# A change to a kernel

A Trainium2 kernel in raw Bass. Each change is traced through the code before it is run; then its result is given, and at the end why.

## The inputs

From the reference program:

~~~python
D_MODEL = 1024
BATCH = 1
SEQ = 256
DEPTH = 2
D_FF = 2816
FFN_HALF = 0.5
DN_HEAD_DIM = 128
DN_HEADS = D_MODEL // 128
DN_WIDTH = DN_HEADS * DN_HEAD_DIM
DN_CONV = 4
DN_CHUNK = 64
SB_HEAD_DIM = 128
SB_HEADS = D_MODEL // 128
SB_WIDTH = SB_HEADS * SB_HEAD_DIM
SB_BLOCK = 128
IN_SIZES = (3 * DN_WIDTH, DN_WIDTH, DN_HEADS, DN_HEADS, SB_WIDTH, SB_WIDTH, SB_WIDTH, D_MODEL, D_MODEL)
N_IN = 4 * DN_WIDTH + 2 * DN_HEADS + 3 * SB_WIDTH + 2 * D_MODEL
RMS_EPS = 1e-6
L2_EPS = 1e-6
HEAD_DIM = 64
MLA_HEADS = 6
MLA_NOPE = 64
MLA_ROPE = 32
MLA_V = 64
MLA_Q_RANK = 256
MLA_KV_RANK = 128
ROPE_THETA = 10000.0
MLA_Q_BLOCK = 128
MOBA_HEADS = 6
MOBA_BLOCK = 256
MOBA_TOPK = 3
MOBA_Q_CHUNK = 32
DIL_PATTERNS = ((128, 1), (512, 4), (2048, 16))
DIL_GROUP_HEADS = 4
DIL_HEADS = DIL_GROUP_HEADS * len(DIL_PATTERNS)
N_ALIBI = DIL_HEADS + MOBA_HEADS
N_BRANCHES = 3
NORM_EPS = 1e-6
NEG_INF = -1e30
MLA_IN = MLA_Q_RANK + MLA_KV_RANK + MLA_ROPE
MLA_OUT = MLA_HEADS * MLA_V
def setup_inputs(seed=0):
    out = dict(first_inputs(seed))
    for name, value in second_inputs(seed + 1).items():
        if name != "x":
            out[name + "_2"] = value
    return out
def setup_inputs(seed=0):
    import zlib
    import numpy as np
    out = dict(_drawn_inputs(seed))
    spreads = {}
    factors = {'ffn1_norm_2': 8.0,
     'mix_norm_2': 8.0,
     'q_norm_2': 8.0,
     'kv_norm_2': 8.0,
     'ffn2_norm_2': 8.0,
     'final_norm_2': 5.171}
    for name, (base, spread) in spreads.items():
        noise = np.random.default_rng([zlib.crc32(name.encode()), seed]).standard_normal(out[name].shape)
        drawn = base * np.exp(spread * noise) if base else spread * noise
        out[name] = jnp.asarray(drawn.astype(out[name].dtype))
    for name, factor in factors.items():
        out[name] = (out[name] * factor).astype(out[name].dtype)
    return out
~~~

## The kernel

This version passes the check below. Parts that the changes do not touch are left out, as marked.

~~~python
from contextlib import ExitStack
import numpy as np
import concourse.bass as bass
from concourse import mybir
F32 = mybir.dt.float32
F32R = mybir.dt.float32r
ACT = mybir.ActivationFunctionType
ALU = mybir.AluOpType
AX = mybir.AxisListType
ds = bass.ds
P = 128
D = 1024
KC = D // P
# ... lines 14 to 16 left out
LAYERS = 2
UNITS = F // 256
ITEM = 2048
RING = 3
# ... lines 21 to 90 left out
START = RING
class Phase:
    def __init__(self, base, loads, items, before):
        self.base, self.loads, self.items, self.before = base, list(loads), items, before
    def freed(self, j):
        if not isinstance(j, int) or j >= RING:
            return self.base + (j - 2 + START)
        former = max(i for i in range(self.before) if i % RING == j)
        return self.base + (former + 1 - self.before + START)
# ... lines 100 to 105 left out
def plan(first, second):
    out = []
    base0, loads0 = 0, [0] * RING
    for lists in (first, second):
        base, loads, phases = 0, [0] * RING, []
        for k, items in enumerate(lists):
            phases.append(Phase(base, loads, items, len(lists[k - 1])))
            loads, base = phases[-1].after(), base + len(items)
        out.append((phases, base, loads, base0, loads0))
        base0 += LAYERS * base
        loads0 = [a + LAYERS * b for a, b in zip(loads0, loads)]
    return out
def in_layer(block_plan, k, layer):
    phases, n, loads, base0, loads0 = block_plan
    p = phases[k]
    return Phase(layer * n + (base0 + p.base), [layer * loads[s] + (loads0[s] + p.loads[s]) for s in range(RING)],
                 p.items, p.before)
# ... lines 123 to 127 left out
def build(nc, a, consts_dram, out_dram):
    where = const_table()[1]
    ncol = max(b for _, b in where.values())
    with ExitStack() as ctx:
# ... lines 132 to 145 left out
        dta = put("dt_alog", [LAYERS, 2, HEADS])
        spare = put("spare", [START])
# ... lines 148 to 152 left out
        xn_hi = put("xn_hi", [KC, T], F32R)
        xn_lo = put("xn_lo", [KC, T], F32R)
# ... lines 155 to 167 left out
        bank = [ctx.enter_context(nc.psum_tensor(f"bank{b}", [P, 512], F32)) for b in range(8)]
        pair = [b[:, :].rearrange("p (c t) -> p c t", c=2) for b in bank]
# ... lines 170 to 178 left out
        s_lo = sem("item_lo")
        s_used = sem("item_used")
# ... lines 181 to 201 left out
        plans = plan(first, second)
        LAST = len(first) - 1
        blocks = DEV_BLOCKS
        def norm_index(block, layer, k):
            per = LAST if LAST > 1 else 2
            return layer * per + (LAYERS * per * block + k)
        def ffn_index(block, layer, k):
            return layer * 2 + (LAYERS * 2 * block + k)
# ... lines 210 to 221 left out
        def bring(sp, slot, dst, src, free=None):
            sp.lower_val(src.offset * 4)
            if free is not None:
                sp.wait_ge(s_lo, free)
            sp.dma_start(dst, src).then_inc(loaded[slot], 16)
        def split_hi(act, p, j):
            slot, n = j % RING, width(p.items[j][0])
            act.wait_ge(loaded[slot], p.loaded(j))
            act.wait_ge(s_used, p.freed(j))
            act.activation(w_hi[slot][:, 0:n], raw[slot][:, 0:n], ACT.Copy).then_inc(s_hi, 1)
        def split_lo(dve, p, j):
            slot, n = j % RING, width(p.items[j][0])
            dve.wait_ge(s_hi, p.base + (j + 1))
            dve.tensor_tensor(w_lo[slot][:, 0:n], raw[slot][:, 0:n], w_hi[slot][:, 0:n].bitcast(F32),
                              ALU.subtract).then_inc(s_lo, 1)
# ... lines 237 to 240 left out
        def first_item(pe, p, q):
            pe.wait_ge(s_lo, p.base + (1 + START))
            hi, lo = slot_view(w_hi[0], KC, 256), slot_view(w_lo[0], KC, 256)
            for kc in range(KC):
                pe.wait_ge(s_xlo, q * KC + (kc + 1))
                for c in range(2):
                    mm = product(pe, pair[first_bank_of[p.items[0][0]]][:, c, :], hi[:, kc, P * c:P * c + P], lo[:, kc, P * c:P * c + P],
                                 xn_hi[:, kc, :], xn_lo[:, kc, :], kc == 0 and c == 0, kc == KC - 1, True)
            mm.then_inc(s_used, 1)
# ... lines 250 to 257 left out
        def by_tiles(pe, p, j, out, in_hi, in_lo, ready, count):
            slot = j % RING
            pe.wait_ge(s_lo, p.base + (j + 1 + START))
            hi, lo = slot_view(w_hi[slot], KC, 256), slot_view(w_lo[slot], KC, 256)
            for kc in range(KC):
                if kc % 2 == 0:
                    pe.wait_ge(ready, count + (kc // 2 + 1))
                for c in range(2):
                    mm = product(pe, out[:, c, :], hi[:, kc, P * c:P * c + P], lo[:, kc, P * c:P * c + P],
                                 in_hi[:, kc, :], in_lo[:, kc, :], kc == 0 and c == 0, kc == KC - 1, True)
            mm.then_inc(s_used, 1)
# ... lines 269 to 276 left out
        def norm_act(act, p, q):
            split_hi(act, p, 0)
            split_hi(act, p, 1)
# ... lines 280 to 283 left out
            for kc in range(KC):
                act.wait_ge(s_xn, q * KC + (kc + 1))
                act.activation(xn_hi[:, kc, :], work[:, kc, :], ACT.Copy).then_inc(s_xhi, 1)
            split_hi(act, p, 2)
# ... lines 288 to 301 left out
        def norm_scale(dve, q):
            dve.wait_ge(s_root, q + 1)
            dve.reciprocal(rstd[:, :], root[:, :])
            dve.drain()
            dve.tensor_tensor(diag[:, :, :], over(ident, NT), bc(rstd[:, :], P), ALU.mult).then_inc(s_diag, 1)
            dve.wait_ge(s_ss, q * 2 + 2)
        def norm_tile(dve, q, gain, kc):
            dve.scalar_tensor_tensor(out=work[:, kc, :], in0=x[:, kc, :], scalar=vec[:, gain + kc:gain + kc + 1],
                                     in1=bank[5][:, 0:T], op0=ALU.mult, op1=ALU.mult).then_inc(s_xn, 1)
        def norm_dve(dve, p, q, gain):
            split_lo(dve, p, 0)
            norm_scale(dve, q)
            for kc in range(KC + 1):
                if kc < KC:
                    norm_tile(dve, q, gain, kc)
                if kc:
                    dve.wait_ge(s_xhi, q * KC + kc)
                    dve.tensor_tensor(xn_lo[:, kc - 1, :], work[:, kc - 1, :], xn_hi[:, kc - 1, :].bitcast(F32),
                                      ALU.subtract).then_inc(s_xlo, 1)
            split_lo(dve, p, 1)
            split_lo(dve, p, 2)
        def ffn_sp(sp, p, gate_w, gate_at, up_w, up_at, down_w):
# ... lines 324 to 335 left out
            with sp.Fori(2, UNITS, 1) as u:
                unit(u, (2, 0, 1))
            put_in(2, rows(down_w)[:, 2 * UNITS - 2:2 * UNITS, :], 2, D, FFN_ITEMS - 1)
        def ffn_pe(pe, p, q, f):
# ... lines 340 to 343 left out
            def project(j, slot, b):
                pe.wait_ge(s_lo, p.base + (j + 1 + START))
                features(pe, slot, pair[b], xn_hi, xn_lo).then_inc(s_used, 1)
            def down(j, slot, u, par, last=False):
                pe.wait_ge(s_hlo, f * UNITS + (u + 1))
                pe.wait_ge(s_lo, p.base + (j + 1 + START))
                hi, lo = slot_view(w_hi[slot], 2, D), slot_view(w_lo[slot], 2, D)
                def part(kk, m):
                    return product(pe, pair[m // 2][:, m % 2, :], hi[:, kk, P * m:P * m + P],
                                   lo[:, kk, P * m:P * m + P], hid_hi[par][:, kk, :], hid_lo[par][:, kk, :],
                                   False, last and kk == 1, True)
                if last:
                    for g in range(4):
                        for kk in range(2):
                            for m in (2 * g, 2 * g + 1):
                                mm = part(kk, m)
                        mm.then_inc(s_down if g < 3 else s_used, 1)
                else:
                    for kk in range(2):
                        for m in range(KC):
                            mm = part(kk, m)
                    mm.then_inc(s_used, 1)
# ... lines 366 to 368 left out
            with pe.Fori(1, UNITS, 2) as u:
# ... lines 370 to 376 left out
        def ffn_act(act, p, q, f):
            norm_act(act, p, q)
            def turn(u, j, par, slots):
                act.wait_ge(s_used, p.base + (j + 1 + START))
                act.activation(gate_act[:, :, :], pair[4 + 2 * par], ACT.Silu).then_inc(s_gact, 1)
# ... lines 382 to 384 left out
            def next_hi(j, slot, n_loaded):
                act.wait_ge(loaded[slot], n_loaded)
                act.wait_ge(s_used, p.freed(j))
# ... lines 388 to 400 left out
            with act.Fori(1, UNITS - 2, 2) as u:
# ... lines 402 to 405 left out
        def ffn_dve(dve, p, q, f, gain):
            def lo(j, slot):
                dve.wait_ge(s_hi, p.base + (j + 1))
                dve.tensor_tensor(w_lo[slot][:, :], raw[slot][:, :], w_hi[slot][:, :].bitcast(F32),
                                  ALU.subtract).then_inc(s_lo, 1)
            norm_dve(dve, p, q, gain)
            def unit(u, j, par, slots):
                dve.wait_ge(s_gact, f * UNITS + (u + 1))
                dve.wait_ge(s_used, p.base + (j + 2 + START))
                dve.tensor_tensor(hidden[par][:, :, :], gate_act[:, :, :], pair[5 + 2 * par], ALU.mult).then_inc(s_hid, 1)
                lo(j + 3, slots[0])
                dve.wait_ge(s_hhi, f * UNITS + (u + 1))
                dve.tensor_tensor(hid_lo[par][:, :, :], hidden[par][:, :, :], hid_hi[par][:, :, :].bitcast(F32),
                                  ALU.subtract).then_inc(s_hlo, 1)
# ... lines 420 to 422 left out
            with dve.Fori(1, UNITS - 2, 2) as u:
# ... lines 424 to 427 left out
            for b in range(4):
                if b < 3:
                    dve.wait_ge(s_down, f * 3 + (b + 1))
                else:
                    dve.wait_ge(s_used, p.base + (FFN_ITEMS + START))
                s = slice(2 * b, 2 * b + 2)
                dve.scalar_tensor_tensor(out=x[:, s, :], in0=pair[b], scalar=0.5, in1=x[:, s, :],
                                         op0=ALU.mult, op1=ALU.add).then_inc(s_x, 1)
# ... lines 436 to 555 left out
        def mixer1_proj_pe(pe, pm, q, l):
            norm_pe(pe, q)
            first_item(pe, pm, q)
            def item(j, slot, kind="feature", first=False):
                if not first:
                    pe.wait_ge(s_read, l * N1 + (j - 2))
                pe.wait_ge(s_lo, pm.base + (j + 1 + START))
                if kind == "ba":
                    mm = tokens(pe, slot, pair[slot], xn_hi, xn_lo, n=16)
                elif kind == "sbv":
                    mm = tokens(pe, slot, pair[slot], xn_hi, xn_lo)
                else:
                    mm = features(pe, slot, pair[slot], xn_hi, xn_lo)
                mm.then_inc(s_used, 1)
# ... lines 570 to 583 left out
            with pe.Fori(3, 12, 3) as j:
# ... lines 585 to 596 left out
        def mixer1_proj_act(act, pm, q, l):
# ... lines 598 to 601 left out
            for j, (kind, _) in enumerate(MIX1):
                act.wait_ge(s_used, pm.base + (j + 1 + START))
                b = pair[j % RING]
# ... lines 605 to 622 left out
                if 0 <= n < 16:
                    act.drain()
# ... lines 625 to 631 left out
                if j + 3 < N1:
                    split_hi(act, pm, j + 3)
# ... lines 634 to 637 left out
        def mixer1_proj_dve(dve, pm, q, l):
            norm_dve(dve, pm, q, V_MIX)
            for j, (kind, _) in enumerate(MIX1):
                if kind in "kqv":
# ... lines 642 to 646 left out
                    for back in range(4):
                        for c in range(2):
                            col = V_CONV + 24 * (3 - back) + tile0 + c
                            w = vec[:, col:col + 1]
                            if back == 0:
                                ins = dve.tensor_scalar(acc[:, c, :], src[:, c, :], w, None, ALU.mult)
                            else:
                                ins = dve.scalar_tensor_tensor(
                                    out=acc[:, c, back:T], in0=src[:, c, 0:T - back], scalar=w,
                                    in1=acc[:, c, back:T], op0=ALU.mult, op1=ALU.add)
                        if back < 3:
                            dve.drain()
                    ins.then_inc(s_conv, 1)
                n = j - STEP0 - 1
                if 0 <= n < 16:
                    dve.wait_ge(s_hroot, l * 16 + (n + 1))
                    dve.reciprocal(hinv[n % 2][:, :], hroot[n % 2][:, :])
                    dve.drain()
                    if n >= 2:
                        dve.wait_ge(s_hss, l * 32 + (2 * n - 2))
                    dve.tensor_tensor(hdiag[n % 2][:, :, :], over(ident, 4), bc(hinv[n % 2][:, :], P),
                                      ALU.mult).then_inc(s_hdiag, 1)
                if j >= DECAYS0 - 1:
                    decays_dve(dve, l, 0, j - DECAYS0 + 1)
                if j + 3 < N1:
                    split_lo(dve, pm, j + 3)
# ... lines 673 to 675 left out
                if 0 <= n < 16:
                    k, qq = head_pair(n)
                    row = pair[4 + n % 2]
                    dve.wait_ge(s_hss, l * 32 + (2 * n + 2))
                    if n < HEADS:
                        dve.tensor_tensor(k, k, row[:, 0, :], ALU.mult)
                        dve.scalar_tensor_tensor(out=qq, in0=qq, scalar=float(P) ** -0.5, in1=row[:, 1, :],
                                                 op0=ALU.mult, op1=ALU.mult).then_inc(s_hnorm, 1)
                    else:
                        dve.scalar_tensor_tensor(out=k, in0=k, scalar=vec[:, V_SBK:V_SBK + 1], in1=row[:, 0, :],
                                                 op0=ALU.mult, op1=ALU.mult)
                        dve.scalar_tensor_tensor(out=qq, in0=qq, scalar=vec[:, V_SBQ:V_SBQ + 1], in1=row[:, 1, :],
                                                 op0=ALU.mult, op1=ALU.mult).then_inc(s_hnorm, 1)
        def delta_gates_act(act, l):
            act.drain()
# ... lines 691 to 694 left out
            act.drain()
            act.activation(small["softp"][:, :, :], small["absy"][:, :, :], ACT.Exp, scale=-1.0)
            act.drain()
# ... lines 698 to 703 left out
        def delta_gates_dve(dve, l, step):
            if step == -3:
                dve.wait_ge(s_read, l * N1 + 13)
                dve.tensor_tensor(small["y"][:, :, :], ba[:, :, HEADS:2 * HEADS],
                                  dta[:, ds(l, 1), 0, :].to_broadcast([P, 2, HEADS]), ALU.add).then_inc(s_sm_d, 1)
            if step == 1:
                dve.wait_ge(s_sm_a, l * 2 + 1)
                dve.scalar_tensor_tensor(out=small["softp"][:, :, :], in0=small["y"][:, :, :], scalar=0.0,
                                         in1=small["absy"][:, :, :], op0=ALU.max, op1=ALU.add)
                dve.drain()
                dve.scalar_tensor_tensor(out=small["graw"][:, :, :], in0=small["softp"][:, :, :], scalar=-1.0,
                                         in1=small["alog_e"][:, 0:1, :].to_broadcast([P, 2, HEADS]),
                                         op0=ALU.mult, op1=ALU.mult).then_inc(s_sm_d, 1)
            if step == 3:
                dve.wait_ge(s_sm_p, l + 1)
                dve.tensor_copy(small["gcum"][:, :, :], bank[6][:, 0:16].rearrange("p (c h) -> p c h", c=2))
                dve.drain()
                dve.tensor_tensor(small["gend"][:, :, :], bank[6][:, 16:32].rearrange("p (c h) -> p c h", c=2),
                                  small["gcum"][:, :, :], ALU.subtract).then_inc(s_sm_d, 1)
            if step == 5:
                dve.wait_ge(s_sm_a, l * 2 + 2)
                dve.scalar_tensor_tensor(out=small["nbeg"][:, :, :], in0=small["egc"][:, :, :], scalar=-1.0,
                                         in1=small["beta"][:, :, :], op0=ALU.mult, op1=ALU.mult)
# ... lines 727 to 775 left out
        def decays_dve(dve, l, G, step):
            g = l * 2 + G
            def logs(c):
                dve.wait_ge(s_gb, g * 2 + (c + 1))
                for h in range(4):
                    ins = dve.scalar_tensor_tensor(
                        out=De[:, c, h, :], in0=b4[(3, 7)[c]][:, h, :],
                        scalar=small["gcum"][:, c, 4 * G + h:4 * G + h + 1], in1=C["decay_mask"],
                        op0=ALU.subtract, op1=ALU.add)
                ins.then_inc(s_dm, 1)
            def l_and_attention(c):
                dve.wait_ge(s_De, g * 2 + (c + 1))
                dve.wait_ge(s_kkq, g * 2 + (c + 1))
                for i, h in enumerate((0, 2)):
                    o = key_products()[i]
                    dve.tensor_tensor(Mi[:, c, h:h + 2, :], o[:, :, 0, :], De[:, c, h:h + 2, :], ALU.mult)
                    dve.tensor_tensor(At[:, c, h:h + 2, :], o[:, :, 1, :], De[:, c, h:h + 2, :], ALU.mult)
                dve.drain()
                dve.tensor_tensor(Mi[:, c], Mi[:, c], b4[4], ALU.mult).then_inc(s_tu, 1)
            def beta_v(c):
                dve.wait_ge(s_vt, g * 3 + (c + 1))
                dve.tensor_tensor(vT[:, heads4(G), tok(c)], b4[(3, 7)[c]], bc(small["beta"][:, c, heads4(G)], P),
                                  ALU.mult).then_inc(s_r, 1)
            if step == 0:
                dve.drain()
                if G:
                    dve.wait_ge(s_o, g)
                for c in range(2):
                    dve.tensor_tensor(gt[:, c], over(C["triu"], 4), bc(small["graw"][:, c, heads4(G)], P), ALU.mult)
                    dve.tensor_tensor(bt[:, c], over(ident, 4), bc(small["beta"][:, c, heads4(G)], P),
                                      ALU.mult).then_inc(s_gbt, 1)
# ... lines 807 to 874 left out
        def delta_act(act, po, l, G):
# ... lines 876 to 878 left out
            else:
                split_hi(act, po, 0)
                split_hi(act, po, 1)
            for s in range(1, 7):
# ... lines 883 to 886 left out
                if G == 0 and s == 2:
                    split_hi(act, po, 2)
# ... lines 889 to 897 left out
        def delta_dve(dve, po, l, G):
# ... lines 899 to 902 left out
            else:
                split_lo(dve, po, 0)
            for c in range(2):
                dve.wait_ge(s_xm, g * 14 + (c + 1))
                dve.tensor_tensor(Ui[:, c], over(ident, 4), Ms[:, c], ALU.subtract)
                dve.tensor_tensor(Ti[:, c], over(ident, 4), b4[c], ALU.subtract).then_inc(s_tu, 1)
            if G == 0:
                split_lo(dve, po, 1)
            for s in range(1, 7):
                for c in range(2):
                    dve.wait_ge(s_tum, g * 12 + (s * 2 + c - 1))
                    if s < 6:
                        dve.tensor_tensor(Ti[:, c], Ti[:, c], b4[2 + c], ALU.subtract)
                    dve.tensor_tensor(Ui[:, c], Ui[:, c], b4[4 + c], ALU.subtract).then_inc(s_tu, 1)
                stick_dve(dve, l, 2 * G + STICK_STEP[s][1], STICK_STEP[s][0])
                if G == 0 and s == 2:
                    split_lo(dve, po, 2)
            dve.wait_ge(s_vt, g * 3 + 3)
            dve.tensor_tensor(kT[:, heads4(G), tok(0)], b4[1], bc(small["dend"][:, 0, heads4(G)], P),
                              ALU.mult).then_inc(s_r, 1)
            dve.wait_ge(s_vn0m, g * 4 + 3)
            for h in range(4):
                r1 = vT[:, 4 * G + h, tok(1)]
                ins = dve.scalar_tensor_tensor(out=r1, in0=b4[2][:, h, :],
                                               scalar=small["nbeg"][:, 1, 4 * G + h:4 * G + h + 1], in1=r1,
                                               op0=ALU.mult, op1=ALU.add)
            ins.then_inc(s_r1, 1)
        def delta_pool(pool, l, G):
# ... lines 931 to 934 left out
            for s in range(7):
                for c in range(2):
# ... lines 937 to 940 left out
                    pool.tensor_tensor(Ms[:, c], Mi[:, c], over(C[f"level{s}"], 4), ALU.mult).then_inc(s_ms, 1)
                if s == 0:
                    pool.tensor_tensor(qd, qT[:, heads4(G), tok(1)], egb[:, :, :], ALU.mult).then_inc(s_qd, 1)
# ... lines 944 to 971 left out
        def stick_act(act, po, l, r, step):
            both = lg[:, 2 * (r % 2):2 * (r % 2) + 2, :]
            if step == "scores":
                if r == 0:
                    act.wait_ge(s_lo, po.base + (1 + START))
# ... lines 977 to 981 left out
                act.drain()
                act.activation(both, both, ACT.Exp, scale=-1.0)
                act.drain()
# ... lines 985 to 993 left out
        def stick_dve(dve, l, r, step):
            if step == "scores":
                dve.wait_ge(s_ln, l * 4 + (r + 1))
                for i in range(2):
                    w = lg[:, 2 * (r % 2) + i, :]
                    dve.scalar_tensor_tensor(out=w, in0=bank[6 + i][:, 0:384], scalar=0.0, in1=w,
                                             op0=ALU.max, op1=ALU.add)
                dve.drain()
                for i in range(2):
                    w = lg[:, 2 * (r % 2) + i, :].rearrange("p (a n) -> p a n", a=3)[:, 0:3:2, :]
                    dve.tensor_tensor(w, w, over(C["sb_mask"][:, 0:P], 2), ALU.mult).then_inc(s_sp, 1)
            if step == "out":
                for i in range(2):
                    h = 2 * r + i
                    dve.wait_ge(s_obhi, l * 8 + (h + 1))
                    dve.tensor_tensor(ob_lo[:, h, :], bank[6 + i][:, 0:256], ob_hi[:, h, :].bitcast(F32),
                                      ALU.subtract).then_inc(s_oblo, 1)
        def out1_pe(pe, po, l):
# ... lines 1012 to 1021 left out
            for i in range(4):
                pe.wait_ge(s_lo, po.base + (i + 1 + START))
                features(pe, i % RING, pair[i], ob_hi, ob_lo).then_inc(s_used, 1)
# ... lines 1025 to 1033 left out
            by_tiles(pe, po, 4, pair[4], oa_hi, oa_lo, s_oalo, l * 4)
            for j in range(5, 8):
                pe.wait_ge(s_lo, po.base + (j + 1 + START))
                features(pe, j % RING, pair[j], oa_hi, oa_lo).then_inc(s_used, 1)
            by_tiles(pe, po, 8, pair[4], xn_hi, xn_lo, s_mlo, l * 4)
            for j in range(9, 12):
                pe.wait_ge(s_lo, po.base + (j + 1 + START))
                features(pe, j % RING, pair[j - 4], xn_hi, xn_lo).then_inc(s_used, 1)
        def out1_act(act, po, l):
            act.drain()
            for g in range(2):
                act.activation(osq[:, 4 * g:4 * g + 4, :], qT[:, 4 * g:4 * g + 4, :], ACT.Square).then_inc(s_osq, 1)
            split_hi(act, po, 3)
# ... lines 1047 to 1049 left out
            for i in range(4):
                act.wait_ge(s_oa, l * 4 + (i + 1))
                act.activation(oa_hi[:, 2 * i:2 * i + 2, :], zs[:, 2 * i:2 * i + 2, :], ACT.Copy).then_inc(s_oahi, 1)
                if i:
                    split_hi(act, po, 3 + i)
            split_hi(act, po, 7)
            for i in range(4):
                act.wait_ge(s_mg, l * 4 + (i + 1))
                act.activation(xn_hi[:, 2 * i:2 * i + 2, :], merged[:, 2 * i:2 * i + 2, :],
                               ACT.Copy).then_inc(s_mhi, 1)
                if i:
                    split_hi(act, po, 7 + i)
            split_hi(act, po, 11)
        def out1_dve(dve, po, l):
            dve.wait_ge(s_oroot, l + 1)
            dve.reciprocal(oinv[:, :], oroot[:, :])
            dve.drain()
            def diagonal(i):
                if i >= 2:
                    dve.wait_ge(s_orow, l * 4 + (i - 1))
                dve.tensor_tensor(odiag[i % 2][:, :, :], over(ident, 4), bc(oinv[:, 4 * i:4 * i + 4], P),
                                  ALU.mult).then_inc(s_odiag, 1)
            diagonal(0)
            diagonal(1)
            for i in range(4):
                s = slice(2 * i, 2 * i + 2)
                dve.wait_ge(s_orow, l * 4 + (i + 1))
                dve.tensor_tensor(qT[:, s, :], qT[:, s, :], pair[4 + i], ALU.mult)
                dve.drain()
                dve.scalar_tensor_tensor(out=zs[:, s, :], in0=qT[:, s, :], scalar=vec[:, V_DN_OUT:V_DN_OUT + 1],
                                         in1=zs[:, s, :], op0=ALU.mult, op1=ALU.mult).then_inc(s_oa, 1)
# ... lines 1081 to 1083 left out
                dve.wait_ge(s_used, po.base + (i + 1 + START))
                dve.tensor_tensor(gates[:, sb, :], pair[i], gates[:, sb, :], ALU.mult)
                dve.wait_ge(s_oahi, l * 4 + (i + 1))
                dve.tensor_tensor(oa_lo[:, s, :], zs[:, s, :], oa_hi[:, s, :].bitcast(F32),
                                  ALU.subtract).then_inc(s_oalo, 1)
                if i == 2:
                    dve.wait_ge(s_lo, po.base + (5 + START))
                    split_lo(dve, po, 5)
            split_lo(dve, po, 6)
            split_lo(dve, po, 7)
            dve.drain()
            for i in range(4):
                s = slice(2 * i, 2 * i + 2)
                dve.wait_ge(s_used, po.base + (i + 5 + START))
                dve.tensor_tensor(gates[:, s, :], pair[4 + i], gates[:, s, :], ALU.mult)
                dve.drain()
                dve.tensor_tensor(merged[:, s, :], gates[:, s, :], gates[:, 8 + 2 * i:10 + 2 * i, :],
                                  ALU.add).then_inc(s_mg, 1)
                dve.wait_ge(s_mhi, l * 4 + (i + 1))
                dve.tensor_tensor(xn_lo[:, s, :], merged[:, s, :], xn_hi[:, s, :].bitcast(F32),
                                  ALU.subtract).then_inc(s_mlo, 1)
                if i:
                    split_lo(dve, po, 7 + i)
            split_lo(dve, po, 11)
            for i in range(4):
                s = slice(2 * i, 2 * i + 2)
                dve.wait_ge(s_used, po.base + (9 + i + START))
                dve.tensor_tensor(x[:, s, :], pair[4 + i], x[:, s, :], ALU.add).then_inc(s_x, 1)
# ... lines 1112 to 1130 left out
        def mixer1_pool(pool, po, l):
            for G in range(2):
                delta_pool(pool, l, G)
            split_lo(pool, po, 3)
            split_lo(pool, po, 4)
        mixer_sp, mixer_pe, mixer_act, mixer_dve = [mixer1_sp], [mixer1_pe], [mixer1_act], [mixer1_dve]
        slopes = [2.0 ** (-8.0 * (i + 1) / 18) for i in range(18)]
        gates2 = put("gates2", [3 * KC, T], at=shared)
# ... lines 1139 to 1160 left out
        merged2 = put("merged2", [KC, T], at=shared + 43008)
        part = [put(f"part{i}", [2, T], at=shared + 55296 + 2048 * i) for i in range(6)]
        s2_read = sem("proj2_read")
# ... lines 1164 to 1178 left out
        s_F = sem("unit_copied")
        s_G = sem("unit_out")
        s_H = sem("unit_out_hi")
        s_L = sem("unit_out_lo")
        s2_mg = sem("merged2_ready")
        s2_mhi = sem("merged2_upper")
        s2_mlo = sem("merged2_lower")
        N2 = len(MIX2)
# ... lines 1187 to 1205 left out
        def unit_at(j):
            return [n for n, u in enumerate(units) if u[0] == j]
# ... lines 1208 to 1217 left out
                    return [(v, cols(a["w_out_2"][l], at))]
                return [(v[:, 0:3, :], cols(a["w_br_mla_2"][l], at)), (v[:, 3:6, :], cols(a["w_br_moba_2"][l], at)),
                        (v[:, 6:8, :], cols(a["w_br_dil_2"][l], at))]
            bring_phase(sp, pm, proj)
            bring_phase(sp, po, way_out)
        def scores_pe(pe, l, n):
            if n:
                pe.wait_ge(s_B, l * 16 + n)
# ... lines 1226 to 1231 stand in the diff
        T_BANK = (6, 4, 5)
        def transposes_pe(pe, l, n):
            pe.wait_ge(s_D, l * 16 + (n + 1))
            for b in range(len(units[n][1])):
                for i in range(3):
                    mm = pe.transpose(bank[T_BANK[b]][:, P * i:P * i + P], S[:, b, P * i:P * i + P], ident)
            mm.then_inc(s_E, 1)
        def values_pe(pe, l, n):
            _, heads, _, _ = units[n]
            lo = 64 * (n % 2)
            if n >= 2 and n % 2 == 0:
                pe.wait_ge(s_L, l * 8 + n // 2)
            pe.wait_ge(s_F, l * 16 + (n + 1))
            for b, (_, _, v, _, _) in enumerate(heads):
                last = b == len(heads) - 1
                pe.matmul(bank[7][lo:lo + 64, 0:T], v2[:, 0, v:v + 64], PT[:, b, 0:T], start=(b == 0), stop=False,
                          skip_group_check=True)
                mm = pe.matmul(bank[7][lo:lo + 64, P:T], v2[:, 1, v:v + 64], PT[:, b, T:384], start=False, stop=last,
                               skip_group_check=True)
            mm.then_inc(s_G, 1)
# ... lines 1252 to 1257 left out
        def copy_act(act, l, n):
            act.wait_ge(s_E, l * 16 + (n + 1))
            for b in range(len(units[n][1])):
                ins = act.activation(PT[:, b, :], bank[T_BANK[b]][:, 0:384], ACT.Copy)
            ins.then_inc(s_F, 1)
        def out_hi_act(act, l, n):
            act.wait_ge(s_G, l * 16 + (n + 1))
            act.activation(units[n][2][0][:, units[n][3], :], bank[7][:, 0:T], ACT.Copy).then_inc(s_H, 1)
        def out_lo_dve(dve, l, n):
            hi, lo = units[n][2]
            i = units[n][3]
            dve.wait_ge(s_H, l * 8 + (n // 2 + 1))
            dve.tensor_tensor(lo[:, i, :], bank[7][:, 0:T], hi[:, i, :].bitcast(F32), ALU.subtract).then_inc(s_L, 1)
        def max_dve(dve, l, n):
# ... lines 1272 to 1274 left out
            for b, (_, _, _, table, slope) in enumerate(heads):
                dve.scalar_tensor_tensor(out=S[:, b, :], in0=C[table], scalar=float(slope), in1=bank[3 + b][:, 0:384],
                                         op0=ALU.mult, op1=ALU.add)
            dve.drain()
# ... lines 1279 to 1282 left out
        def probs_dve(dve, l, n):
            k = len(units[n][1])
            dve.wait_ge(s_C, l * 16 + (n + 1))
            dve.reciprocal(rden[:, :], den[:, :])
            dve.drain()
            dve.tensor_scalar(S[:, 0:k, 0:P], S[:, 0:k, 0:P], rden[:, 0:1], None, ALU.mult)
            dve.tensor_scalar(S[:, 0:k, P:384], S[:, 0:k, P:384], rden[:, 1:2], None, ALU.mult).then_inc(s_D, 1)
        def mixer2_pe(pe, pm, po, q, l):
            norm_pe(pe, q)
            first_item(pe, pm, q)
            for j, (kind, _) in enumerate(MIX2):
# ... lines 1294 to 1300 stand in the diff
                    continue
                if j >= RING:
                    done = sum(1 for i in range(j - 2) if i != UP)
                    pe.wait_ge(s2_read, l * (N2 - 1) + done)
                for half in range(2):
# ... lines 1306 to 1314 stand in the diff
                    pe.matmul(bank[7][:, 0:T], ones, lsq[:, 0, :], start=True, stop=False)
                    pe.matmul(bank[7][:, 0:T], ones, lsq[:, 1, :], start=False, stop=True)
                    pe.matmul(bank[7][:, T:2 * T], ones, lsq[:, 2, :], start=True, stop=True).then_inc(s_lss, 1)
                if j == UP + 1:
                    turn = C["turn"][0:96, :]
                    pe.wait_ge(s_upr, l * 8 + 8)
                    pe.matmul(bank[3][0:96, 0:T], turn, kr[0:96, :], start=True, stop=True).then_inc(s_turn, 1)
# ... lines 1322 to 1325 left out
        def project2(pe, kind, slot, half):
            n = 128 if kind == "mv2" else 256
            hi, lo = slot_view(w_hi[slot], KC, n), slot_view(w_lo[slot], KC, n)
            out = pair[slot][:, half, 0:n] if kind in ("mv", "mv2", "dv") else pair[slot][:, half, :]
            for kc in range(KC):
                if kind in ("mv", "mv2", "dv"):
                    tk = slice(P * half, P * half + P)
                    mm = product(pe, out, xn_hi[:, kc, tk], xn_lo[:, kc, tk], hi[:, kc, :], lo[:, kc, :],
                                 kc == 0, kc == KC - 1)
                else:
                    at = 64 if kind == "ckv" and half else P * half
                    mm = product(pe, out, hi[:, kc, at:at + P], lo[:, kc, at:at + P], xn_hi[:, kc, :],
                                 xn_lo[:, kc, :], kc == 0, kc == KC - 1)
            return mm
        def up_pe(pe, l):
            slot = UP % RING
            pe.wait_ge(s_llo, l + 1)
            pe.wait_ge(s_L, l * 8 + 3)
            def window(t, at):
                return t[slot][:, at:at + P]
            for i in range(6):
# ... lines 1347 to 1349 left out
                for hh in range(2):
                    h = 2 * (i % 3) + hh
                    out = pair[b][:, hh, :]
# ... lines 1353 to 1362 left out
            for t in range(NT):
                pe.wait_ge(s_upr, l * 8 + (t + 2))
                w = [x_[slot][:, 1152:1920].rearrange("p (h n) -> p h n", h=6)[:, :, 64:128] for x_ in (w_hi, w_lo)]
                tk = slice(P * t, P * t + P)
                mm = product(pe, bank[4 + t][:, 0:384].rearrange("p (h n) -> p h n", h=6), c_hi[:, 2, tk],
                             c_lo[:, 2, tk], w[0], w[1], True, True)
                mm.then_inc(s_used if t else s_up, 1)
        def mixer2_act(act, pm, po, q, l):
# ... lines 1371 to 1379 stand in the diff
                            act.wait_ge(s_up, l * 7 + (i + 1))
                        else:
                            act.wait_ge(s_used, pm.base + (j + 1 + START))
                        if i < 6:
                            dst, src = (qm, km)[i // 3], pair[(3, 4, 5, 6, 7, 3)[i]]
                            act.activation(dst[:, 2 * (i % 3):2 * (i % 3) + 2, :], src, ACT.Copy).then_inc(s_upr, 1)
                        else:
                            act.activation(v2[:, i - 6, 0:384], bank[i - 2][:, 0:384], ACT.Copy).then_inc(s_upr, 1)
                else:
                    act.wait_ge(s_used, pm.base + (j + 1 + START))
# ... lines 1390 to 1401 left out
                        t = 2 * (j - 7)
                        ins = act.activation(dil[:, t:t + 2, :], b, ACT.Copy, scale=0.125 if t < 6 else 1.0)
                    elif kind in ("mv", "mv2", "dv"):
                        n = 128 if kind == "mv2" else 256
                        at = {"mv": 384, "mv2": 640}.get(kind, 768 + 256 * (j - 13))
                        ins = act.activation(v2[:, :, at:at + n], b[:, :, 0:n], ACT.Copy)
                    else:
# ... lines 1409 to 1418 stand in the diff
                if j == 3:
                    act.wait_ge(s_lss, l + 1)
                    act.activation(lroot[:, 0, :], bank[7][:, 0:T], ACT.Sqrt, bias=eps_col[:, 3:4], scale=96.0 / 256)
                    act.activation(lroot[:, 1, :], bank[7][:, T:2 * T], ACT.Sqrt, bias=eps_col[:, 0:1],
                                   scale=1.0 / P).then_inc(s_lroot, 1)
                if j == 5:
                    act.wait_ge(s_lat, l + 1)
                    act.activation(c_hi[:, :, :], latent[:, :, :], ACT.Copy).then_inc(s_lhi, 1)
            out2_act(act, po, l)
# ... lines 1428 to 1435 stand in the diff
                    for i in range(4):
                        if i:
                            dve.drain()
                        dve.wait_ge(s_turn, l * 4 + (i + 1))
                        m = 1 if i == 0 else 2
                        t = kr[0:96, :].unsqueeze(1) if i == 0 else qm[0:96, 2 * i - 2:2 * i, :]
                        src = pair[3 + i][0:96, 0:m, :]
                        dve.tensor_tensor(turned[0:96, 0:m, :], src, over(C["sin"], m)[0:96], ALU.mult)
                        dve.tensor_tensor(t, t, over(C["cos"], m)[0:96], ALU.mult)
                        dve.drain()
                        ins = dve.tensor_tensor(t, t, turned[0:96, 0:m, :], ALU.add)
                        if i == 0:
# ... lines 1448 to 1454 stand in the diff
                    split_lo(dve, pm, j + 3)
                if j == 3:
                    dve.wait_ge(s_lroot, l + 1)
                    dve.reciprocal(linv[:, :, :], lroot[:, :, :])
                    dve.drain()
                    for i in range(3):
                        ins = dve.scalar_tensor_tensor(out=latent[:, i, :], in0=latent[:, i, :],
                                                       scalar=vec[:, V_QN + i:V_QN + i + 1], in1=linv[:, i // 2, :],
                                                       op0=ALU.mult, op1=ALU.mult)
                    ins.then_inc(s_lat, 1)
                if j == 5:
                    dve.wait_ge(s_lhi, l + 1)
                    dve.tensor_tensor(c_lo[:, :, :], latent[:, :, :], c_hi[:, :, :].bitcast(F32),
# ... lines 1468 to 1522 stand in the diff
                dve.tensor_tensor(x[:, s, :], pair[(6, 7, 0, 1)[i]], x[:, s, :], ALU.add).then_inc(s_x, 1)
        s2_gate = sem("gates2_ready")
        mixer_sp.append(mixer2_sp)
        mixer_pe.append(mixer2_pe)
        mixer_act.append(mixer2_act)
        mixer_dve.append(mixer2_dve)
        W = a
# ... lines 1530 to 1542 left out
        def _(sp):
            sp.dma_start(consts[:, :], consts_dram).then_inc(s_const, 16)
            sp.dma_start(stage[:, :, :], W["x"].rearrange("b (t p) d -> p (b t) d", p=P)).then_inc(s_const, 16)
            for b in (0, 1):
                for l in range(LAYERS):
# ... lines 1548 to 1560 left out
            for b in blocks:
                with sp.Fori(0, LAYERS, 1) as l:
                    ffn_sp(sp, in_layer(plans[b], 0, l), *ffn_weights[b, 0](l))
                    if not DEV_FFN:
                        mixer_sp[b](sp, in_layer(plans[b], 1, l), in_layer(plans[b], 2, l), l)
                    ffn_sp(sp, in_layer(plans[b], LAST, l), *ffn_weights[b, 1](l))
# ... lines 1567 to 1572 left out
        def _(pe):
            pe.wait_ge(s_const, 16 * n_setup)
            for b in range(4):
                n = ROWS1 if b < 2 else ROWS2
                pe.transpose(bank[7][:, P * b:P * b + n], vrows[0:n, b, :],
                             ident[0:n, 0:n]).then_inc(s_used if b < START else s_vT, 1)
            for g in range(4):
                if g >= 2:
                    pe.wait_ge(s_x, g - 1)
                for kc in (2 * g, 2 * g + 1):
                    for t in range(NT):
                        mm = pe.transpose(pair[g % 2][:, kc % 2, P * t:P * t + P],
                                          stage[:, t, P * kc:P * kc + P], ident)
                mm.then_inc(s_xT, 1)
            for b in blocks:
                with pe.Fori(0, LAYERS, 1) as l:
                    ffn_pe(pe, in_layer(plans[b], 0, l), norm_index(b, l, 0), ffn_index(b, l, 0))
                    if not DEV_FFN:
                        mixer_pe[b](pe, in_layer(plans[b], 1, l), in_layer(plans[b], 2, l), norm_index(b, l, 1), l)
                    ffn_pe(pe, in_layer(plans[b], LAST, l), norm_index(b, l, LAST - 1 if LAST > 1 else 1),
# ... lines 1593 to 1602 left out
        def _(act):
            act.wait_ge(s_setup, 1)
            for b in blocks:
                with act.Fori(0, LAYERS, 1) as l:
                    ffn_act(act, in_layer(plans[b], 0, l), norm_index(b, l, 0), ffn_index(b, l, 0))
                    if not DEV_FFN:
                        mixer_act[b](act, in_layer(plans[b], 1, l), in_layer(plans[b], 2, l), norm_index(b, l, 1), l)
                    ffn_act(act, in_layer(plans[b], LAST, l), norm_index(b, l, LAST - 1 if LAST > 1 else 1),
# ... lines 1611 to 1621 left out
        def _(dve):
# ... lines 1623 to 1626 left out
            for i in range(START):
                dve.memset(spare[:, i:i + 1], 0.0).then_inc(s_lo, 1)
# ... lines 1629 to 1633 left out
            for g in range(4):
                dve.wait_ge(s_xT, g + 1)
                dve.tensor_copy(x[:, 2 * g:2 * g + 2, :], pair[g % 2]).then_inc(s_x, 1)
            for b in blocks:
                with dve.Fori(0, LAYERS, 1) as l:
                    n = ROWS1 if b == 0 else ROWS2
                    dve.drain()
                    dve.tensor_copy(vec[:, 0:n], vecs[:, ds(l + 2 * b, 1), 0:n].rearrange("p a n -> p (a n)"))
                    dve.drain()
                    ffn_dve(dve, in_layer(plans[b], 0, l), norm_index(b, l, 0), ffn_index(b, l, 0), V_FFN1)
                    if not DEV_FFN:
                        mixer_dve[b](dve, in_layer(plans[b], 1, l), in_layer(plans[b], 2, l), norm_index(b, l, 1), l)
                    ffn_dve(dve, in_layer(plans[b], LAST, l), norm_index(b, l, LAST - 1 if LAST > 1 else 1),
                            ffn_index(b, l, 1), V_FFN2)
            q = QF
            dve.drain()
            dve.tensor_copy(vec[:, 0:ROWS2], vecs[:, 3, 0:ROWS2])
            dve.drain()
            norm_scale(dve, q)
            for kc in range(KC):
                norm_tile(dve, q, V_FINAL, kc)
        @block.gpsimd
# ... lines 1656 to 1661 stand in the diff
    nc = bacc.Bacc("TRN2", target_bir_lowering=False, num_devices=1)
    arrays = {f"in_{n}": np.ascontiguousarray(inputs[n]) for n in INPUTS}
    arrays["in_consts"] = const_table()[0]
    drams = {n: nc.dram_tensor(n, v.shape, mybir.dt.from_np(v.dtype), kind="ExternalInput").ap()
             for n, v in arrays.items()}
    out = nc.dram_tensor("out_0", (1, T, D), F32, kind="ExternalOutput").ap()
    build(nc, {n: drams[f"in_{n}"] for n in INPUTS}, drams["in_consts"], out)
    return run_bass_kernel_spmd(nc, [arrays], core_ids=[0]).results[0]["out_0"]
~~~

## The check

Each version is built for the chip and then run in the instruction-level simulator with its race detector on. The run must end, and the outputs must be finite and agree with the reference within bounds. A version can fail by a data race, a semaphore race, a deadlock, NaN or inf, wrong values, a read of memory that it has not written, or a refusal by the build. The simulator fills memory that was never written with NaN and refuses most reads of bytes that still belong to an earlier tile.

## Change 1, to the kernel above

~~~diff
--- before.py
+++ after.py
@@ -1226,6 +1226,8 @@
             if n == 6:
                 pe.wait_ge(s_rope, l * 4 + 4)
             for b, (q, k, _, _, _) in enumerate(units[n][1]):
+                if b == 1:
+                    pe.wait_ge(s_F, l * 16 + n)
                 pe.matmul(bank[3 + b][:, 0:P], q[:, 0:P], k[:, 0:P], start=True, stop=True)
                 mm = pe.matmul(bank[3 + b][:, P:384], q[:, P:T], k[:, 0:T], start=True, stop=True)
             mm.then_inc(s_A, 1)
@@ -1294,7 +1296,6 @@
                 if j == 0:
                     continue
                 slot = j % RING
-                before, now = unit_at(j - 1), unit_at(j)
                 pe.wait_ge(s_lo, pm.base + (j + 1 + START))
                 if kind == "up":
                     up_pe(pe, l)
@@ -1306,9 +1307,12 @@
                     mm = project2(pe, kind, slot, half)
                     if half == 1:
                         mm.then_inc(s_used, 1)
-                    for n in before:
-                        (transposes_pe, values_pe)[half](pe, l, n)
-                for n in now:
+                    if half == 0:
+                        for n in unit_at(j - 2):
+                            values_pe(pe, l, n)
+                for n in unit_at(j - 1):
+                    transposes_pe(pe, l, n)
+                for n in unit_at(j):
                     scores_pe(pe, l, n)
                 if j == 3:
                     pe.wait_ge(s_lsq, l + 1)
@@ -1371,9 +1375,8 @@
             norm_act(act, pm, q)
             for j, (kind, _) in enumerate(MIX2):
                 b = pair[j % RING]
-                before, now = unit_at(j - 1), unit_at(j)
-                for n in before:
-                    copy_act(act, l, n)
+                if j == N2 - 1:
+                    split_hi(act, po, 0)
                 if kind == "up":
                     for i in range(8):
                         if i < 7:
@@ -1409,10 +1412,12 @@
                         t = 2 * (j - UP - 1)
                         ins = act.activation(gates2[:, t:t + 2, :], b, ACT.Copy)
                     ins.then_inc(s2_read, 1)
-                for n in before:
+                for n in unit_at(j - 2):
                     if n % 2:
                         out_hi_act(act, l, n)
-                for n in now:
+                for n in unit_at(j - 1):
+                    copy_act(act, l, n)
+                for n in unit_at(j):
                     exp_act(act, l, n)
                 if j + 3 < N2:
                     split_hi(act, pm, j + 3)
@@ -1428,8 +1433,9 @@
         def mixer2_dve(dve, pm, po, q, l):
             norm_dve(dve, pm, q, V_MIX)
             for j, (kind, _) in enumerate(MIX2):
-                before, now = unit_at(j - 1), unit_at(j)
-                for n in before:
+                if j == N2 - 1:
+                    split_lo(dve, po, 0)
+                for n in unit_at(j - 2):
                     if n % 2:
                         out_lo_dve(dve, l, n)
                 if j == UP + 1:
@@ -1448,7 +1454,7 @@
                             dve.drain()
                             ins = dve.tensor_copy(km[64:96, :, :], kr[64:96, :].unsqueeze(1).to_broadcast([32, 6, T]))
                         ins.then_inc(s_rope, 1)
-                for n in now:
+                for n in unit_at(j):
                     max_dve(dve, l, n)
                     probs_dve(dve, l, n)
                 if j + 3 < N2:
@@ -1468,55 +1474,60 @@
                                       ALU.subtract).then_inc(s_llo, 1)
             out2_dve(dve, po, l)
         def out2_pe(pe, po, l):
-            pe.wait_ge(s_L, l * 8 + 8)
             outs = ((o_mla, 0, 3), (o_mob, 3, 3), (o_dil, 6, 2))
+            pe.wait_ge(s2_read, l * (N2 - 1) + (N2 - 1))
             for j in range(4):
                 pe.wait_ge(s_lo, po.base + (j + 1 + START))
                 if j >= 2:
                     pe.wait_ge(s2_mg, l * 4 + (j - 1))
                 for b, ((hi, lo), k0, k) in enumerate(outs):
+                    if j == 0 and b == 2:
+                        values_pe(pe, l, 15)
+                        pe.wait_ge(s_L, l * 8 + 8)
                     mm = features(pe, j % RING, pair[3 * (j % 2) + b], hi, lo, k=k, off=256 * k0)
                 mm.then_inc(s_used, 1)
-            pe.wait_ge(s2_mlo, l * 4 + 4)
-            for j in range(4, 8):
+            by_tiles(pe, po, 4, pair[6], xn_hi, xn_lo, s2_mlo, l * 4)
+            for j in range(5, 8):
                 pe.wait_ge(s_lo, po.base + (j + 1 + START))
                 features(pe, j % RING, pair[(6, 7, 0, 1)[j - 4]], xn_hi, xn_lo).then_inc(s_used, 1)
         def out2_act(act, po, l):
-            for j in range(3):
-                split_hi(act, po, j)
+            split_hi(act, po, 1)
+            out_hi_act(act, l, 15)
+            split_hi(act, po, 2)
             act.drain()
             for i in range(3):
                 gate = gates2[:, KC * i:KC * i + KC, :]
                 act.activation(gate, gate, ACT.Sigmoid).then_inc(s2_gate, 1)
-            for j in range(8):
-                if j + 3 < 8:
-                    split_hi(act, po, j + 3)
+            for j in range(5):
+                split_hi(act, po, j + 3)
                 if j < 4:
                     s = slice(2 * j, 2 * j + 2)
                     act.wait_ge(s2_mg, l * 4 + (j + 1))
                     act.activation(xn_hi[:, s, :], merged2[:, s, :], ACT.Copy).then_inc(s2_mhi, 1)
         def out2_dve(dve, po, l):
-            for j in range(3):
-                split_lo(dve, po, j)
+            split_lo(dve, po, 1)
+            out_lo_dve(dve, l, 15)
+            split_lo(dve, po, 2)
             dve.wait_ge(s2_gate, l * 3 + 3)
-            for j in range(8):
+            for j in range(4):
                 s = slice(2 * j, 2 * j + 2)
-                if j < 4:
-                    dve.wait_ge(s_used, po.base + (j + 1 + START))
-                    p = part[3 * (j % 2):3 * (j % 2) + 3]
-                    for i in range(3):
-                        dve.tensor_tensor(p[i][:, :, :], pair[3 * (j % 2) + i],
-                                          gates2[:, KC * i + 2 * j:KC * i + 2 * j + 2, :], ALU.mult)
-                    dve.drain()
-                    dve.tensor_tensor(p[0][:, :, :], p[0][:, :, :], p[1][:, :, :], ALU.add)
-                    dve.drain()
-                    dve.tensor_tensor(merged2[:, s, :], p[0][:, :, :], p[2][:, :, :], ALU.add).then_inc(s2_mg, 1)
-                if j + 3 < 8:
+                dve.wait_ge(s_used, po.base + (j + 1 + START))
+                p = part[3 * (j % 2):3 * (j % 2) + 3]
+                for i in range(3):
+                    dve.tensor_tensor(p[i][:, :, :], pair[3 * (j % 2) + i],
+                                      gates2[:, KC * i + 2 * j:KC * i + 2 * j + 2, :], ALU.mult)
+                dve.drain()
+                dve.tensor_tensor(p[0][:, :, :], p[0][:, :, :], p[1][:, :, :], ALU.add)
+                dve.drain()
+                dve.tensor_tensor(merged2[:, s, :], p[0][:, :, :], p[2][:, :, :], ALU.add).then_inc(s2_mg, 1)
+                dve.wait_ge(s2_mhi, l * 4 + (j + 1))
+                dve.tensor_tensor(xn_lo[:, s, :], merged2[:, s, :], xn_hi[:, s, :].bitcast(F32),
+                                  ALU.subtract).then_inc(s2_mlo, 1)
+                if j >= 2:
+                    if j == 2:
+                        dve.wait_ge(s_lo, po.base + (5 + START))
                     split_lo(dve, po, j + 3)
-                if j < 4:
-                    dve.wait_ge(s2_mhi, l * 4 + (j + 1))
-                    dve.tensor_tensor(xn_lo[:, s, :], merged2[:, s, :], xn_hi[:, s, :].bitcast(F32),
-                                      ALU.subtract).then_inc(s2_mlo, 1)
+            split_lo(dve, po, 7)
             for i in range(4):
                 s = slice(2 * i, 2 * i + 2)
                 dve.wait_ge(s_used, po.base + (5 + i + START))
@@ -1656,6 +1667,11 @@
         def _(pool):
             with pool.Fori(0, LAYERS, 1) as l:
                 mixer1_pool(pool, in_layer(plans[0], 2, l), l)
+            with pool.Fori(0, LAYERS, 1) as l:
+                po = in_layer(plans[1], 2, l)
+                pool.wait_ge(s_lo, po.base + (3 + START))
+                split_lo(pool, po, 3)
+                split_lo(pool, po, 4)
 def kernel(**inputs):
     import concourse.bacc as bacc
     from concourse.bass_utils import run_bass_kernel_spmd
~~~

### Trace

1. Hunks in order.
- `scores_pe`: new `pe.wait_ge(s_F, l * 16 + n)` before head b = 1 (bank 4).
- `mixer2_pe`: `values_pe` moves to lag 2 (after half 0), `transposes_pe` to after both halves. Banks 3 to 7, `s_D`, `s_E`, `s_F`, `s_G`, `s_L`, `PT`, `S`.
- `mixer2_act`: `split_hi(po, 0)` at j = N2-1; `out_hi_act` at lag 2; `copy_act` after the projection read.
- `mixer2_dve`: `split_lo(po, 0)` at j = N2-1; `out_lo_dve` at lag 2, at the top of the trip.
- `out2_pe`: new `s2_read` wait, `values_pe(15)` inside j = 0, `by_tiles` for item 4.
- `out2_act`, `out2_dve`: `out_hi`/`out_lo` for unit 15; DVE drops `split_lo` 3 and 4.
- GpSimd: a second loop does `split_lo(pool, po, 3)` and `split_lo(pool, po, 4)` on `s_lo`.

2. New order per trip j, with n the unit at j. PE: project half 0, values(n-2), half 1 (`s_used`), transposes(n-1), scores(n). ACT: projection read, out_hi(n-2), copy(n-1), exp(n). DVE: out_lo(n-2), max(n), probs(n). Is there a cycle? values(n-2) waits `s_F >= n-1`, raised by copy(n-2) on ACT trip j-1. transposes(n-1) waits `s_D >= n`, raised by probs(n-1) on DVE trip j-1. scores(n) at b = 1 waits `s_F >= n`, which is copy(n-1), waiting on `s_E >= n` from the transposes just issued, on the projection read, whose `s_used` came earlier on PE, and for odd n on out_hi(n-2), whose values(n-2) came earlier on PE too. With l = 0, n = 4: values(4) at trip j+2 waits `s_L >= 2`, out_lo(3), which DVE issues at the top of trip j+1 after `s_H >= 2` from ACT trip j+1. All point backwards; no cycle.

3. Banks 4 and 5. `T_BANK = (6, 4, 5)`; scores writes `bank[3 + b]`. copy(n-1) reads banks 6, 4, 5 and now runs beside scores(n). Bank 3 (b = 0) is not in `T_BANK`; banks 4 and 5 are written only after `s_F >= n`, carried by the last copy of unit n-1. transposes(n-1) overwrites banks 4, 5 after `s_D >= n`, which follows max(n-1)'s reads and its `dve.drain()`. Bank 6 is rewritten by transposes(n) at trip j+1, after values(n-1) on the same trip waited `s_F >= n`.

4. `PT` is a single buffer. copy(n) writes it after `s_E >= n+1`; values(n-1) reads it earlier on PE in the same trip j+1, before transposes(n). The Trainium skill, TensorE: Matmul & The Clock Gate, states that matmuls start and end in program order, so `s_E` covers those reads. On trips where `continue` skips (`up`), the `units` table at lines 1187 to 1205 decides and is left out.

5. `S` write after read. max(n) writes `S` while transposes(n-1) reads it. max(n) reads the scores banks, so it follows scores(n), which PE issues after transposes(n-1); the wait itself is in lines 1272 to 1274, left out and unchanged, and the PE order of the two is as before.

6. Bank 7. values(even n) waits `s_L >= n//2`, after out_lo(n-1), which waits `s_H` from out_hi(n-1). values(odd n) writes partitions 64 to 127 before `s_G` releases out_hi. In `up_pe`, `pair[7]` is written behind `s_L >= l*8 + 3`, out_lo(5); DVE now issues out_lo(5) at the top of trip j5+2, and PE needs values(5) on a trip j5+2 that is not UP. Whether unit 5 sits at or before UP-3 is in the left-out table. The `n == 6` wait on `s_rope` places unit 6 after UP+1. The `lsq` sums into bank 7 at j = 3 likewise depend on the first unit's trip.

7. Unit 15. It is handled by hand in `out2`, which fits unit 15 sitting at j = N2-2: transposes and copy at N2-1, values with no trip left. values(15) waits `s_F >= l*16+16` from copy(15) on ACT trip N2-1. ACT: `split_hi(po,1)`, then out_hi(15) waits `s_G >= 16`. `split_hi(po,1)` waits only on `s_used` of mixer items, all ahead of `out2_pe`. PE reaches values(15) after `s_lo >= po.base+4` and `s2_read`. Then `s_L >= 8`: out_lo(15) follows `split_lo(po,1)`, `s_H >= 8`. `split_hi(po,2)` comes after, and nothing there waits on po item 0's `s_used`. `outs[2]` is `o_dil`, read only after `s_L >= 8`; `o_mla` and `o_mob` are read at b = 0, 1 without the removed wait, but values(14) waited `s_L >= 7`, which covers pairs 0 to 6, leaving only the last pair.

8. Early `split_hi(po, 0)` at j = N2-1. It waits `s_used >= po.freed(0)`, with former = the largest i < N2 with i % 3 = 0. If that were N2-1, ACT would wait for PE's item N2-1, which needs `s2_read` only up to item N2-4 and values(14), whose `s_F >= 15` came on ACT trip N2-2; no cycle in either case. `s_hi` order: mixer splits end at trip N2-4, then po 0, 1, 2, 3 to 7: eight, in order. `s_lo` likewise: po 0 is item count po.base+1+3.

9. `out2_pe` banks. j = 0 writes pairs 0, 1, 2 after `s2_read >= l*(N2-1) + N2-1`, the full count of non-`up` reads, so the last projection reads are done. j = 1 writes pairs 3, 4, 5; copy(15) finished before values(15), and max(15) before transposes(15). `by_tiles` into `pair[6]` follows copy(15) too; it starts at kc = 0, c = 0 only, and the second half finds cleared bits and overwrites, the idiom the Trainium skill, PSUM — Partial Sum Buffer, gives. Its waits `s2_mlo >= l*4 + 1..4` match tiles 2j, 2j+1. Items 6, 7 write pairs 0, 1 after `s2_mlo >= 4`, past DVE's reads at j = 2.

10. `s_lo` with two incrementers. Write B = po.base+3. DVE raises B+1, B+2, B+3 (items 0 to 2). Pool waits `s_lo >= B+3`, so its increments follow all of DVE's. Pool raises B+4 after `s_hi >= po.base+4` and B+5 after `s_hi >= po.base+5`. Could item 4 finish before item 3? The Trainium skill, GPSIMD Engine Reference, says each core works through instructions in turn and completion needs all cores, and both touch the same partitions per core; item 4's `s_hi` also needs `s_used` of item 1. DVE waits `s_lo >= B+5` at j = 2 before `split_lo(po,5)`, so B+6, B+7, B+8 follow. Eight increments, totally ordered. Operands `raw`, `w_hi`, `w_lo` are SBUF, legal for Pool. `split_hi(po,3)` waits `freed(3)` = B+1, item 0 used, which covers both `w_hi[0]` and `w_lo[0]`. For l = 1 the wait value grows with `po.base`, so it cannot pass early.

11. Deadlock in the tail. PE j = 3 needs B+4 and `s2_mg >= 2`: independent of DVE j = 2. DVE j = 2 needs B+5: `split_hi(po,4)` needs `s_used` item 1 and ACT past `s2_mg >= 1`. `split_lo(po,5)` needs `split_hi(po,5)`, item 2 used, ACT past `s2_mg >= 2`. `split_lo(po,6)` follows ACT j = 3; `split_lo(po,7)` needs item 4 used, which needs `s2_mlo >= 4`, raised before it. Each resolves. ACT writes `xn_hi` after `s2_mg`, downstream of all mixer projections.

12. Weighing. No printed line shows an unordered access or a cycle. The riskiest new accesses are scores(n) writing banks 4 and 5 beside copy(n-1), closed by `pe.wait_ge(s_F, l * 16 + n)`, and Pool sharing `s_lo`, closed by the B+3 and B+5 waits. The open risk is the unit table around UP and bank 7. The forecast is a pass.

Verdict before the run: it passes the check (chance of passing: 66 in 100).

### Result

The version passed the check.

## Why change 1 passed

A near version failed with a semaphore race:

~~~text
SemaphoreRace: Pool (I-14632) increments semaphore 109:item_lo from 298 to 299 and is not ordered after SP (I-1130)'s wait for it >= 298, which can be met by DVE (I-14194) (incremented it to 298) and also by this update: on hardware the wait may pass after either.
~~~

From that version to this one:

~~~diff
--- before.py
+++ after.py
@@ -1669,6 +1669,8 @@
                 mixer1_pool(pool, in_layer(plans[0], 2, l), l)
             with pool.Fori(0, LAYERS, 1) as l:
-                for j in (3, 4):
-                    split_lo(pool, in_layer(plans[1], 2, l), j)
+                po = in_layer(plans[1], 2, l)
+                pool.wait_ge(s_lo, po.base + (3 + START))
+                split_lo(pool, po, 3)
+                split_lo(pool, po, 4)
 def kernel(**inputs):
     import concourse.bacc as bacc
~~~

The place most open to failure is `s_lo` (`item_lo`). In the second block's output phase it now has two incrementers: DVE for items 0 to 2 and 5 to 7, Pool for items 3 and 4. Waits on it, such as SP's `sp.wait_ge(s_lo, free)`, read the count as "these items are split". That reading holds only if the increments come in item order.

`split_lo` waits only on `s_hi`, which ACT raises for item 3 without waiting for DVE's subtract of item 2. In the near version, Pool's increment for item 3 was therefore not ordered after DVE's for item 2. The message shows this: SP (I-1130) waits for >= 298, and either DVE (I-14194) or Pool (I-14632) can meet it. The printed waits leave items 2 and 3 as the pair: `split_hi(act, po, 3)` waits for item 0 to be used, which follows `s_L >= l * 8 + 8` and so DVE's items 0 and 1, and `split_hi(act, po, 4)` follows `s2_mg >= l * 4 + 1`, which DVE raises after item 2. If Pool came first, SP could refill a `raw` slot that DVE is still reading. That would harm a chip run (not run).

`pool.wait_ge(s_lo, po.base + (3 + START))` holds Pool until DVE's three increments are in. `dve.wait_ge(s_lo, po.base + (5 + START))` holds DVE's item 5 until both of Pool's are in. The deciding rule comes from the message: an increment that a wait did not count, but that could meet it in place of one that it counted, must be ordered after that wait or after the increments that the wait counted. `mixer1_pool` has no such wait but runs `delta_pool` first, which likely orders it through waits not printed.

The trace in hindsight. The forecast was right. Step 10 decided it: with B = po.base+3, Pool waits for B+3, DVE waits for B+5, and the eight increments fall in order. One clause of step 7 is false: `split_hi(po,1)` does not wait only on `s_used`, it also waits on `loaded[slot]`. The pass shows, for the simulator, that this wait closes no cycle.

The pass settles, for the simulator only, the doubts left open in steps 4 and 6 about the `units` table around `UP` and bank 7.

Several steps rested on left-out lines: step 4 (the `units` table), step 5 (the wait inside `max_dve`), step 6 (the positions of units 5 and 6), step 7 (unit 15 inferred at j = N2-2, and `o_dil` as the last pair) and step 9 (the start flag inside `product`).

To carry over. When part of a counted sequence of increments moves to another engine, and a wait can be met by one engine's increment and also by the other's, check each handover in both directions: the increments of the engine taking over must be ordered after the previous engine's increments, or after the waits that those meet; a wait on that same semaphore for the count the previous engine reaches does this. A wait on an upstream semaphore such as `s_hi` does not by itself order the increments.
